# A change to a kernel

A Trainium2 kernel in raw Bass. Each change is traced through the code before it is run; then its result is given, and at the end why.

## The inputs

From the reference program:

~~~python
D_MODEL = 2048
BATCH = 1
SEQ = 256
DEPTH = 1
DEC_BATCH = 8
DEC_SEQ = 8
PAST_LEN = 256
PAGE_SIZE = 128
F32 = jnp.float32
N_META = 16
RMS_EPS = 1e-6
M_H = 4
M_DK = 128
M_DV = 256
M_CHUNK = 64
F_BIAS_INIT = 3.0
A_H = 8
A_DH = 128
IDX_H = 16
IDX_D = 64
TOPK_MAX = 256
Q_BLOCK = 128
REL_BUCKETS = 32
REL_MAX_DIST = 128
PEER_H = 8
PEER_DQ = 256
N_KEYS = 128
N_EXPERTS = N_KEYS * N_KEYS
PEER_TOPK = 16
PEER_BLOCK = 128
IN_SPLITS = (M_H * M_DK, M_H * M_DK, M_H * M_DV, M_H * M_DV, M_H, M_H,
             A_H * A_DH, A_H * A_DH, A_H * A_DH, IDX_H * IDX_D, IDX_D, IDX_H)
P_IN = sum(IN_SPLITS)
MIX = M_H * M_DV + A_H * A_DH
kernel_name = 'mlstm_dsa_peer_hybrid_step'
_drawn_inputs = setup_inputs
def setup_inputs(seed: int = 0) -> dict:
    key = jax.random.key(seed)
    ks = jax.random.split(key, 24)
    n_pages = PAST_LEN // PAGE_SIZE
    n_used = DEC_BATCH * n_pages
    n_pool = n_used + max(1, n_used // 4)
    def nrm(k, shape, s):
        return jax.random.normal(k, shape, F32) * s
    page_table = jax.random.permutation(ks[8], n_pool)[:n_used].reshape(DEC_BATCH, n_pages).astype(jnp.int32)
    return {
        'x_prompt': nrm(ks[0], (BATCH, SEQ, D_MODEL), 1.0),
        'x_sample': nrm(ks[1], (DEC_BATCH, DEC_SEQ, D_MODEL), 1.0),
        'cache_k': nrm(ks[2], (DEPTH, n_pool, PAGE_SIZE, A_H, A_DH), 1.0),
        'cache_v': nrm(ks[3], (DEPTH, n_pool, PAGE_SIZE, A_H, A_DH), 1.0),
        'cache_kidx': nrm(ks[4], (DEPTH, n_pool, PAGE_SIZE, IDX_D), 1.0),
        'state_C': nrm(ks[5], (DEPTH, DEC_BATCH, M_H, M_DK, M_DV), 0.1),
        'state_n': nrm(ks[6], (DEPTH, DEC_BATCH, M_H, M_DK), 0.1),
        'state_m': nrm(ks[7], (DEPTH, DEC_BATCH, M_H), 1.0),
        'page_table': page_table,
        'meta_tokens': nrm(ks[9], (N_META, D_MODEL), 1.0),
        'rel_bias': nrm(ks[10], (REL_BUCKETS, A_H), 0.5),
        'final_norm_g': 1.0 + nrm(ks[11], (D_MODEL,), 0.02),
        'norm1_g': 1.0 + nrm(ks[12], (DEPTH, D_MODEL), 0.02),
        'w_in': nrm(ks[13], (DEPTH, D_MODEL, P_IN), D_MODEL ** -0.5),
        'b_i': nrm(ks[14], (DEPTH, M_H), 0.1),
        'b_f': F_BIAS_INIT + nrm(ks[15], (DEPTH, M_H), 0.1),
        'mh_norm_g': 1.0 + nrm(ks[16], (DEPTH, M_H * M_DV), 0.02),
        'w_out': nrm(ks[17], (DEPTH, MIX, D_MODEL), MIX ** -0.5),
        'norm2_g': 1.0 + nrm(ks[18], (DEPTH, D_MODEL), 0.02),
        'peer_wq': nrm(ks[19], (DEPTH, D_MODEL, PEER_H * PEER_DQ), D_MODEL ** -0.5),
        'peer_k1': nrm(ks[20], (DEPTH, PEER_H, N_KEYS, PEER_DQ // 2), (PEER_DQ // 2) ** -0.5),
        'peer_k2': nrm(ks[21], (DEPTH, PEER_H, N_KEYS, PEER_DQ // 2), (PEER_DQ // 2) ** -0.5),
        'peer_u': nrm(ks[22], (DEPTH, N_EXPERTS, D_MODEL), D_MODEL ** -0.5),
        'peer_v': nrm(ks[23], (DEPTH, N_EXPERTS, D_MODEL), PEER_H ** -0.5),
    }
def setup_inputs(seed=0):
    import zlib
    import numpy as np
    out = dict(_drawn_inputs(seed))
    spreads = {}
    factors = {'final_norm_g': 8.423, 'b_f': 8.0, 'mh_norm_g': 3.107, 'norm2_g': 3.274}
    for name, (base, spread) in spreads.items():
        noise = np.random.default_rng([zlib.crc32(name.encode()), seed]).standard_normal(out[name].shape)
        drawn = base * np.exp(spread * noise) if base else spread * noise
        out[name] = __import__('jax').numpy.asarray(drawn.astype(out[name].dtype))
    for name, factor in factors.items():
        out[name] = (out[name] * factor).astype(out[name].dtype)
    return out
~~~

## The kernel

This version passes the check below. Parts that the changes do not touch are left out, as marked.

~~~python
from contextlib import ExitStack
import numpy as np
import concourse.bass as bass
from concourse import mybir
ALU = mybir.AluOpType
ACT = mybir.ActivationFunctionType
F32 = mybir.dt.float32
I32 = mybir.dt.int32
U32 = mybir.dt.uint32
FR = mybir.dt.float32r
AX_X = mybir.AxisListType.X
P = 128
D = 2048
KC = D // P
META, SEQ, SB, ST = 16, 256, 8, 8
TP = META + SEQ
TS = SB * ST
T = TP + TS
N = SEQ + TS
MH, DK, DV = 4, 128, 256
AH, DH = 8, 128
IH, ID = 16, 64
# ... lines 23 to 25 left out
KS = PAST + ST
# ... lines 27 to 35 left out
C_IG, C_FG = 3072, 3076
C_AQ, C_AK, C_AV, C_IQ, C_IK, C_IW = 3080, 4104, 5128, 6152, 7176, 7240
J_MQ, J_MK, J_MV, J_MO, J_AQ, J_AK, J_AV, J_IQ = 0, 4, 8, 16, 24, 32, 40, 48
NJ = 56
TILES = NJ + 2
# ... lines 41 to 50 left out
BTW = 400
RW = 528
# ... lines 53 to 56 left out
SEEN = (META + P, TP)
SINCE = (0, 112, 240)
SCORE_AT = (0, 256, 400, 416)
SAMPLE_ORDER = (0, 4, 1, 5, 2, 6, 3, 7)
SAMPLE_BANK = {0: 0, 1: 0, 4: 1, 5: 1, 2: 2, 3: 2, 6: 3, 7: 3}
HD = 1024
HSTEPS = 6
# ... lines 64 to 71 stand in the diff
    nf = np.maximum(rel, 1).astype(np.float32)
    scale = np.float32(np.log(128 / half))
    large = half + (np.log(nf / np.float32(half)).astype(np.float32) / scale * np.float32(BUCKETS - half)).astype(np.int32)
    return np.where(rel < half, rel, np.minimum(large, BUCKETS - 1))
def constants():
    p = np.arange(P)
    out = {}
    out["ident"] = np.eye(P)
    out["ones"] = np.ones((P, P))
    out["iota"] = np.tile(np.arange(P), (P, 1))
    s = np.arange(TP)
    out["causal_p"] = np.stack([np.where(s[None] <= META + 128 * i + p[:, None], 0, NEG) for i in range(2)], 1).reshape(P, -1)
    t = META + np.arange(SEQ)
    out["decay_p"] = np.stack([np.where(c + p[:, None] <= t[None], 0, NEG) for c, _ in NAT[:3]], 1).reshape(P, -1)
    r = np.arange(TS)
    same = r[:, None] // ST == r[None] // ST
    out["decay_s"] = np.where(same & (r[:, None] <= r[None]), 0, NEG)
# ... lines 89 to 95 stand in the diff
    out["pick_b"] = out["pick_b"].reshape(TS, -1)
    out["flip"] = np.eye(P)[::-1]
    out["flip_t"] = np.kron(np.eye(AH), np.eye(ST)[::-1])
    out["bucket_hot"] = np.arange(BUCKETS)[:, None] == bucket_of(271 - np.arange(RW))[None]
    at, packed, col = {}, [], 0
    for name, a in out.items():
        at[name] = (col, a.shape)
        packed.append(np.pad(a.astype(np.float32), ((0, P - a.shape[0]), (0, 0))))
        col += a.shape[1]
    return at, np.concatenate(packed, 1)
def plan_jobs():
# ... lines 107 to 116 left out
    early += [(("wcol",), 4)] + [(("ix", *divmod(k, IH)), 4 + (k + 1) % 4) for k in range(2 * IH)]
# ... lines 118 to 151 left out
def build(nc, a, o, consts, const_at):
# ... lines 153 to 155 left out
    def at(name, offset, shape, dt=F32):
        return nc.alloc_sbuf_tensor_at(name, shape, dt, offset=base + offset, align_bytes=4)
    def sem(name):
        return ctx.enter_context(nc.semaphore(name))
# ... lines 160 to 187 left out
    def tail_sync(sp, out, load_values):
# ... lines 189 to 209 left out
        def broadcast(dst, src, done):
            sp.dma_start(dst[:], bass.AP(tensor=src.tensor, offset=src.offset, ap=[[0, P], [1, D]])).then_inc(S[done], 16)
# ... lines 212 to 389 left out
    def weight_high(act, n):
# ... lines 391 to 393 left out
        nc.scalar.copy(wfh[n % NH][:], raw_row(n)[:]).then_inc(S["wk_hi"], 1)
# ... lines 395 to 397 left out
    def tail_scalar(act, link):
# ... lines 399 to 411 left out
        def one_gelu(r):
# ... lines 413 to 423 left out
            if r not in APART:
# ... lines 425 to 428 left out
                src = ident if t < 2 else ident2[:]
                nc.scalar.activation(diag[n % ND][:, 0:COLS[t]], src, ACT.Copy, scale=dot).then_inc(S["diag_done"], 1)
# ... lines 431 to 437 left out
        def project(g, beside):
# ... lines 439 to 470 left out
            for t in tiles:
                for q in range(4):
                    if g:
                        evacuate(("xt", t, q), x2T[t][:, 4 * q:4 * q + 4, :])
                    else:
                        b = take(act, ("xt", 0, q))
                        nc.scalar.copy(lh[:, 4 * q:4 * q + 4, :], b[:].rearrange("p (n w) -> p n w", n=4)).then_inc(S["lhs_hi"], 1)
# ... lines 478 to 537 left out
    def tail_vector(dve, link):
# ... lines 539 to 551 left out
        def head_step(t, h, u):
# ... lines 553 to 569 left out
            else:
                key_of(1)
                nc.vector.scalar_tensor_tensor(expert[t][:, PK * h:PK * h + PK], slot[:, 0, :], float(NK), slot[:, 1, :], ALU.mult, ALU.add).then_inc(S["e_done"], 1)
# ... lines 573 to 575 left out
        def halves():
# ... lines 577 to 579 left out
            for n in range(2):
                half = slice(TS * n, TS * n + TS)
# ... lines 582 to 584 left out
        def row_mean(t):
# ... lines 586 to 588 left out
            nc.vector.tensor_scalar(ssq[0:w, 0:1], yst[0:w, 0:1], 1.0 / D, EPS, ALU.mult, ALU.add).then_inc(S["sums_ms"], 1)
        def row_out(t):
# ... lines 591 to 594 left out
            for d in range(4):
                part = slice(512 * d, 512 * d + 512)
                ins = nc.vector.scalar_tensor_tensor(h1[t][0:w, part], accs[t][d][0:w, :], yst[0:w, 1:2], gf[0:w, part], ALU.mult, ALU.mult)
                if t == 2 or d == 3:
                    ins.then_inc(S["y_done"], 1)
        def one_dot(r):
# ... lines 601 to 603 left out
            nc.vector.tensor_tensor_reduce(u, u, x2n[t][:], 1.0, 0.0, ALU.mult, ALU.add, dots[t % 2][:, j:j + 1]).then_inc(S["dot_done"], 1)
        def apart(r):
# ... lines 606 to 609 left out
            nc.vector.scalar_tensor_tensor(h1[0][:], rows_in[r % NG][:, D:2 * D], dots[0][:, r:r + 1], h1[0][:], ALU.mult, ALU.add).then_inc(S["apart_done"], 1)
# ... lines 611 to 706 left out
    with ctx:
# ... lines 708 to 712 left out
        small = 7232
        PR = 29696
        CH = T * 4
        projT = at("projT", PR, [P, NJ, T])
        xnat = at("xnat", PR, [P, 3, D])
        WR = PR + NJ * CH
        wring = [at(f"wring{s}", WR + s * 16384, [P, KC, LD]) for s in range(2)]
# ... lines 720 to 722 left out
        NR = WR + 33024 + KC * CH
# ... lines 724 to 727 left out
        xnh = at("xnh", NR + 512, [P, KC, T], FR)
        xnl = at("xnl", WR + 33024, [P, KC, T], FR)
# ... lines 730 to 735 left out
            return c1[0:shape[0], c - NC0:c - NC0 + shape[1]]
        rows = 20992
        mrow = at("mrow", rows, [MH, T])
        rrow = at("rrow", rows + CH, [MH, T])
# ... lines 740 to 746 stand in the diff
        bcum = at("bcum", LATE + 2 * CH, [MH, T])
        li = at("li", LATE + 3 * CH, [MH, T])
        bhot = at("bhot", LATE + 5376, [BUCKETS, RW])
        brow = at("brow", LATE + 7488, [AH, RW])
        bt_raw = at("bt_raw", LATE + 9600, [P, AH, BTW])
        ikT = at("ikT", NR + 38400, [P, T])
# ... lines 753 to 757 left out
        wcol = at("wcol", 3968, [P, 2, IH])
# ... lines 759 to 764 left out
        bi = at("bi", small, [MH, 1])
        bf = at("bf", small + 4, [MH, 1])
        m0 = at("m0", small + 8, [MH, SB])
        pages = at("pages", small + 40, [1, SB * 2], I32)
        nrow = at("nrow", small + 104, [SB * MH, P])
        relb = at("relb", small + 616, [BUCKETS, AH])
        npr = at("npr", small + 648, [P, MH])
        nsa = at("nsa", small + 664, [P, SB * MH])
# ... lines 773 to 853 left out
        bank = [ctx.enter_context(nc.psum_tensor(f"bank{i}", [P, 512], F32)) for i in range(8)]
        accs = [bank[4:8], bank[0:4], bank[4:8]]
        rb_dram = nc.dram_tensor("rb_dram", (AH, RW), F32).ap()
        bank_free = [sem(f"bank_free{i}") for i in range(8)]
        mm_ready = sem("mm_ready")
        S = {n: sem(n) for n in (
            "const_in", "ki_sent", "v_sent", "m_sent", "small_in", "x_in0", "x_in1", "x_in2", "g1_in", "mean_done", "rms_done",
            "gate_rows", "bhot_in", "bt_in", "act_step", "vec_step", "square", "square_used",
            "rnorm_sqrt", "rnorm_done", "xn_done", "xnh_done", "xnl_done", "w_hi", "w_lo", "w_in0", "w_in1",
            "proj_mm", "proj_lo", "proj_hi", "gates", "gates_ln", "rows_done", "rows_exp",
# ... lines 864 to 874 left out
        def take(eng, key):
            eng.wait_ge(mm_ready, JOB[key] + 1)
            return bank[HOME[key]]
        def give(ins, key):
            return ins.then_inc(bank_free[HOME[key]], 1)
        def evacuated(eng, key):
            eng.wait_ge(bank_free[HOME[key]], TURN[key] + 1)
        def banks_idle(eng, key, which=range(8)):
            for b in which:
                n = sum(1 for k in JOB if HOME[k] == b and JOB[k] <= JOB[key])
# ... lines 885 to 895 stand in the diff
        block = ctx.enter_context(nc.Block())
        outs_sent = [0]
        @block.sync
        def _(sp):
            def out(dst, src):
                outs_sent[0] += 1
# ... lines 902 to 910 stand in the diff
                    dst, src = wring[b % 2][:], a["w_in"][0].rearrange("(k p) n -> p k n", p=P)[:, :, col:col + LD]
                sp.dma_start(dst, src).then_inc(S[f"w_in{b % 2}"], 16)
            sp.dma_start(c0[:], consts[:, 0:NC0]).then_inc(S["const_in"], 16)
            xp, xs, mt = a["x_prompt"][0], a["x_sample"].rearrange("b t d -> (b t) d"), a["meta_tokens"]
            sp.dma_start(xnat[0:META, 0, :], mt).then_inc(S["x_in0"], 16)
            sp.dma_start(xnat[META:P, 0, :], xp[0:P - META]).then_inc(S["x_in0"], 16)
            g = a["norm1_g"][0]
            sp.dma_start(g1[:], bass.AP(tensor=g.tensor, offset=g.offset, ap=[[0, P], [1, D]])).then_inc(S["g1_in"], 16)
            sp.dma_start(xnat[:, 1, :], xp[P - META:2 * P - META]).then_inc(S["x_in1"], 16)
            sp.dma_start(xnat[0:META, 2, :], xp[2 * P - META:SEQ]).then_inc(S["x_in2"], 16)
            sp.dma_start(xnat[META:META + TS, 2, :], xs).then_inc(S["x_in2"], 16)
# ... lines 922 to 927 left out
            sp.dma_start(bi[:], a["b_i"].rearrange("a h -> h a")).then_inc(S["small_in"], 16)
            sp.dma_start(bf[:], a["b_f"].rearrange("a h -> h a")).then_inc(S["small_in"], 16)
# ... lines 930 to 942 left out
            src = bass.AP(tensor=rb_dram.tensor, offset=rb_dram.offset, ap=[[1, P], [RW, AH], [1, BTW]])
            sp.dma_start(bt_raw[:], src).then_inc(S["bt_in"], 16)
            for h in range(AH):
                src = bass.AP(tensor=rb_dram.tensor, offset=rb_dram.offset + RW * h + 8, ap=[[1, ST], [1, KS]])
                sp.dma_start(bs_raw[ST * h:ST * h + ST], src).then_inc(S["bt_in"], 16)
# ... lines 948 to 965 left out
            def rows_out(name, i, c=None):
                c0_, w_ = NAT[i]
                if i < 3:
                    dst = o[f"{name}_prompt"][0, 0]
                    dst = dst.rearrange("t h d -> t (h d)") if name != "kidx" else dst
                    dst = dst[c0_:c0_ + w_]
                else:
                    dst = o[f"{name}_sample"][0].rearrange("b t h d -> (b t) (h d)") if name != "kidx" \
                        else o[f"{name}_sample"][0].rearrange("b t d -> (b t) d")
                if c is not None:
                    dst = dst[:, c:c + 512]
# ... lines 977 to 1000 left out
            sp.dma_start(o["m_prompt"][0].rearrange("a h -> h a"), mrow[:, TP - 1:TP], allow_slow_non_contiguous=True).then_inc(S["m_sent"], 16)
            sp.dma_start(o["m_sample"][0].rearrange("b h -> h b"),
                         mrow[:, TP:T].rearrange("h (b t) -> h b t", t=ST)[:, :, ST - 1], allow_slow_non_contiguous=True).then_inc(S["m_sent"], 16)
# ... lines 1004 to 1029 left out
        def _(pe):
            def open_bank(key):
                if TURN[key]:
                    pe.wait_ge(bank_free[HOME[key]], TURN[key])
                return bank[HOME[key]]
            def close(mm):
                mm.then_inc(mm_ready, 1)
            def flip(out_, in_, rows):
                return pe.transpose(out_, in_, ident[0:rows, 0:rows])
            def index_step(i, h):
                e = ID * (h % 2)
                t0 = META + P * i
                b = open_bank(("ix", i, h))
                close(pe.matmul(b[:, 0:SEEN[i]], projT[e:e + ID, J_IQ + h // 2, t0:t0 + P], ikT[e:e + ID, 0:SEEN[i]], start=True, stop=True))
            def weight_tile(n):
                w, t0 = tile_width(n), tile_tokens(n)
# ... lines 1046 to 1053 stand in the diff
                    pe.wait_ge(S["gate_rows"], 1)
                for k in range(KC):
                    pe.matmul(dst_, hi[:, k, :], xnh[:, k, t0:T], start=(k == 0), stop=False)
                    pe.matmul(dst_, hi[:, k, :], xnl[:, k, t0:T], start=False, stop=False)
                    mm = pe.matmul(dst_, lo[:, k, :], xnh[:, k, t0:T], start=False, stop=(k == KC - 1))
                mm.then_inc(S["proj_mm"], 1)
            def head_rows(h):
# ... lines 1061 to 1065 left out
                pe.matmul(b[:, 0:N], sel, rrow[:, META:T], start=True, stop=True)
                close(pe.matmul(b[:, N:N + TS], sel, wrow[:, TP:T], start=True, stop=True))
                b = open_bank(("mS", h))
                for j in range(3):
                    c, w = NAT[j]
                    pe.matmul(b[0:w, SCORE_AT[j]:SCORE_AT[j] + SEQ - SINCE[j]], projT[:, J_MK + h, c:c + w], projT[:, J_MQ + h, META + SINCE[j]:TP], start=True, stop=True)
                close(pe.matmul(b[0:TS, SCORE_AT[3]:SCORE_AT[3] + TS], projT[:, J_MK + h, TP:T], projT[:, J_MQ + h, TP:T], start=True, stop=True))
                for f in range(2):
                    b = open_bank(("nV", h, f))
                    for j, (c, w) in enumerate(NAT):
                        mm = flip(b[0:w, j * P:(j + 1) * P], projT[:, J_MV + 2 * h + f, c:c + w], P)
# ... lines 1077 to 1112 left out
            def head_turns(h):
# ... lines 1114 to 1120 left out
                for i in range(2):
                    evacuated(pe, ("mN", h, i))
                    for c in range(2):
                        mm = flip(b[:, (2 * c + i) * P:(2 * c + i + 1) * P], hnorm[i][:, c * P:(c + 1) * P], P)
# ... lines 1125 to 1127 left out
                for c in range(2):
                    flip(b[:, c * TS:(c + 1) * TS], hnormS[:, c * P:(c + 1) * P], TS)
# ... lines 1130 to 1132 left out
            for i, (_, w) in enumerate(XTILES):
                pe.wait_ge(S["xn_done"], i + 1)
                for q in range(4):
                    b = open_bank(("x", i, q))
                    for c in range(4):
                        mm = flip(b[:, c * w:(c + 1) * w], xnat[0:w, i, (4 * q + c) * P:(4 * q + c + 1) * P], w)
                    close(mm)
# ... lines 1140 to 1146 stand in the diff
                        close(pe.matmul(open_bank(("bt", h))[:, 0:BTW], const("flip"), bt_raw[:, h, :], start=True, stop=True))
                if n == HEAD_FIRST - 2:
                    b = open_bank(("cols",))
                    pe.wait_ge(S["rows_done"], 1)
                    pe.wait_ge(S["rows_exp"], 1)
                    for j, (c, w) in enumerate(NAT):
                        mm = flip(b[0:w, MH * j:MH * j + MH], crow[:, c:c + w], MH)
                    for j, (c, w) in enumerate(NTILES):
                        mm = flip(b[0:w, 16 + MH * j:16 + MH * j + MH], erow[:, META + c:META + c + w], MH)
                    close(mm)
                    close(flip(open_bank(("n0",))[:, 0:SB * MH], nrow[:], SB * MH))
                    pe.wait_ge(S["head_zero"], 1)
                if HEAD_FIRST <= n < HEAD_FIRST + 4 * MH:
                    (head_rows, head_sums, head_states, head_turns)[(n - HEAD_FIRST) % 4]((n - HEAD_FIRST) // 4)
# ... lines 1161 to 1167 stand in the diff
                        index_step(*divmod(k, IH))
                weight_tile(n)
                if n == 1:
                    b = open_bank(("gcols",))
                    pe.wait_ge(S["small_in"], 16 * SMALL_LOADS)
                    close(flip(b[:, 0:56], grow[:], 56))
# ... lines 1174 to 1177 left out
            for n in range(TILES - 4, TILES):
# ... lines 1179 to 1181 left out
            for i, (c, w) in enumerate(NAT):
                mm = flip(b[0:w, ID * i:ID * i + ID], ikT[0:ID, c:c + w], ID)
            close(mm)
            for i, (c, w) in enumerate(NAT):
                for q, j in ((2, J_AV), (3, J_AV + 4), (4, J_AK), (5, J_AK + 4)):
                    b = open_bank(("nat", i, q))
                    for n in range(4):
                        mm = flip(b[0:w, n * P:(n + 1) * P], projT[:, j + n, c:c + w], P)
# ... lines 1190 to 1255 left out
            for q in range(SB + 2):
# ... lines 1257 to 1276 left out
                if q == SB:
                    b = open_bank(("sQ",))
                    close(flip(b[0:TS, 0:AH * ST], newS[:], AH * ST))
# ... lines 1280 to 1284 left out
            tail_tensor(pe, open_bank, close, flip)
        @block.scalar
        def _(act):
# ... lines 1288 to 1298 left out
            def token_high(i):
                c, w = XTILES[i]
                for q in range(4):
                    b = take(act, ("x", i, q))
# ... lines 1303 to 1320 stand in the diff
            def index_relu(i, h):
                k = i * IH + h
                if k >= 3:
                    act.wait_ge(S["relu_used"], k - 2)
                b = take(act, ("ix", i, h))
                give(nc.scalar.activation(relu[k % 3][:, 0:SEEN[i]], b[:, 0:SEEN[i]], ACT.Relu), ("ix", i, h))
            def head_decay(h):
                for f in range(2):
                    b = take(act, ("nV", h, f))
                    nc.scalar.copy(mv_nat[:, 0:2, P * f:P * f + P], b[:, 0:2 * P].rearrange("p (j e) -> p j e", j=2))
                    nc.scalar.copy(mv_nat[0:META, 2, P * f:P * f + P], b[0:META, 2 * P:3 * P])
                    give(nc.scalar.copy(mv_nat[0:TS, 3, P * f:P * f + P], b[0:TS, 3 * P:4 * P]), ("nV", h, f))
# ... lines 1333 to 1338 left out
                nc.scalar.mul(dlast[:], gated[:, :, SEQ - 1], scale_k).then_inc(S["decay_done"], 1)
                act.wait_ge(S["decay_raw"], 2 * h + 2)
                nc.scalar.activation(decayS[:], decayS[:], ACT.Exp).then_inc(S["decay_done"], 1)
            def head_squares(h):
                b = take(act, ("nK", h))
                nc.scalar.mul(mk_nat[:], b[0:TS, 3 * P:4 * P], scale_k).then_inc(S["mk_copied"], 1)
# ... lines 1345 to 1351 left out
                b = bank[HOME["nK", h]]
# ... lines 1353 to 1356 left out
                give(ins, ("nK", h))
# ... lines 1358 to 1360 left out
            nc.scalar.activation(rms1[:, 5:6], ident[:, 0:1], ACT.Sqrt)
            row_square(0)
            row_square(1)
            token_high(0)
# ... lines 1365 to 1374 stand in the diff
                        index_relu(*divmod(k, IH))
                if n == 4:
                    act.wait_ge(S["gates"], 1)
                    link(nc.scalar.activation(tmp[:], tmp[:], ACT.Exp, scale=-1.0))
                    nc.scalar.activation(tmp[:], tmp[:], ACT.Ln, bias=1.0).then_inc(S["gates_ln"], 1)
                elif n == 9:
                    act.wait_ge(S["rows_done"], 1)
                    nc.scalar.activation(erow[:], mrow[:], ACT.Exp, scale=-1.0)
                    nc.scalar.activation(wrow[:, TP:T], wrow[:, TP:T], ACT.Exp).then_inc(S["rows_exp"], 1)
                elif HEAD_FIRST < n <= HEAD_FIRST + 4 * MH and (n - HEAD_FIRST) % 4 == 1:
# ... lines 1385 to 1387 left out
                elif HEAD_FIRST < n <= HEAD_FIRST + 4 * MH and (n - HEAD_FIRST) % 4 == 2:
                    head_squares((n - HEAD_FIRST - 2) // 4)
                elif n == 38:
                    name, count = evacuated_by(2 + SLOTS.index(J_MO + 7))
                    act.wait_ge(S[name], count)
                    link(nc.scalar.activation(projT[:, J_MO:J_MO + 8, META:T], projT[:, J_MO:J_MO + 8, META:T], ACT.Sigmoid))
            b = take(act, ("natki",))
            for i, (_, w) in enumerate(NAT):
                ins = nc.scalar.copy(nki[0:w, i, :], b[0:w, ID * i:ID * i + ID])
            give(ins, ("natki",))
            for i, (_, w) in enumerate(NAT):
                for q in (4, 5):
                    b = take(act, ("nat", i, q))
                    give(nc.scalar.copy(natk[2 * i + q % 2][0:w, :], b[0:w, :]), ("nat", i, q))
# ... lines 1402 to 1425 left out
            nc.scalar.copy(lh[:], mixA[:]).then_inc(S["lhs_hi"], 1)
            for q in range(SB + 1):
# ... lines 1428 to 1431 left out
                if q:
# ... lines 1433 to 1436 left out
                    give(nc.scalar.copy(pz[:, 0:2, :, TS - ST:TS], b[:, 0:2 * AH * ST].rearrange("p (n h t) -> p n h t", n=2, h=AH)), ("sP", n))
# ... lines 1438 to 1440 left out
            give(nc.scalar.copy(outS[:], b[:]), ("sO",))
            weight_high(act, 2)
            b = take(act, ("sT2",))
            give(nc.scalar.copy(mixC[:, AH:2 * AH, :], b[:].rearrange("p (h t) -> p h t", h=AH)), ("sT2",))
            tail_scalar(act, link)
        @block.gpsimd
        def _(pool):
# ... lines 1448 to 1456 left out
            for h in range(MH):
                pool.wait_ge(S["decay_done"], 2 * h + 2)
                pool.wait_ge(S["mk_copied"], h + 1)
# ... lines 1460 to 1466 stand in the diff
            for n in range(2):
                rows_ = slice(ID * n, ID * n + ID)
                for c in range(IH // 2):
                    ins = nc.gpsimd.tensor_copy(iqz[rows_, :, (2 * c + n) * ST:(2 * c + n + 1) * ST],
                                                projT[rows_, J_IQ + c, TP:T].rearrange("p (b t) -> p b t", t=ST))
# ... lines 1472 to 1480 left out
            nc.gpsimd.tensor_copy(kiT[:, :, PAST:KS], ikT[:, TP:T].rearrange("p (b t) -> p b t", t=ST)).then_inc(S["iqz_done"], 1)
# ... lines 1482 to 1492 left out
        def _(dve):
# ... lines 1494 to 1498 left out
            def row_scale(i):
# ... lines 1500 to 1502 left out
                nc.vector.tensor_scalar(r, r, 1.0 / D, EPS, ALU.mult, ALU.add).then_inc(S["mean_done"], 1)
# ... lines 1504 to 1507 left out
            def token_low(i):
                c, w = XTILES[i]
                for q in range(4):
                    b = take(dve, ("x", i, q))
                    dve.wait_ge(S["xnh_done"], 4 * i + q + 1)
                    give(nc.vector.tensor_tensor(xnl[:, 4 * q:4 * q + 4, c:c + w], b[:, 0:4 * w].rearrange("p (n w) -> p n w", n=4),
# ... lines 1514 to 1532 stand in the diff
            def scans(spans):
                for c, w, start in spans:
                    nc.vector.tensor_tensor_scan(bcum[:, c:c + w], lf[:, c:c + w], tmp[:, c:c + w], 0.0, ALU.add, ALU.add)
                    ins = nc.vector.tensor_tensor_scan(mrow[:, c:c + w], lf[:, c:c + w], li[:, c:c + w], start, ALU.add, ALU.max)
                link(ins)
            def gate_rows():
                link(nc.vector.tensor_tensor(rrow[:], bcum[:], mrow[:], ALU.subtract))
                nc.vector.tensor_tensor(crow[:], li[:], bcum[:], ALU.subtract)
                nc.vector.tensor_tensor(wrow[:, TP:T].rearrange("h (b t) -> h b t", t=ST), rrow[:, TP:T].rearrange("h (b t) -> h b t", t=ST),
                                        m0[:].rearrange("h (b a) -> h b a", a=1).to_broadcast([MH, SB, ST]), ALU.add).then_inc(S["rows_done"], 1)
            def index_sum(i, h):
                evacuated(dve, ("ix", i, h))
                k = i * IH + h
                w = SEEN[i]
                if h == 0:
                    ins = nc.vector.tensor_scalar(keep[i][:, 0:w], relu[k % 3][:, 0:w], wcol[:, i, 0:1], None, ALU.mult)
                else:
                    ins = nc.vector.scalar_tensor_tensor(keep[i][:, 0:w], relu[k % 3][:, 0:w], wcol[:, i, h:h + 1], keep[i][:, 0:w], ALU.mult, ALU.add)
                ins.then_inc(S["relu_used"], 1)
                dve.wait_ge(S["relu_used"], k + 1)
            def best_eight(i, n):
                causal = const("causal_p")[:, i * TP:i * TP + SEEN[i]]
                scores = keep[i][:, 0:SEEN[i]]
                if n == 0:
                    link(nc.vector.tensor_tensor(scores, scores, causal, ALU.add))
# ... lines 1558 to 1563 left out
            def head_decay(h):
                b = take(dve, ("mR", h))
                for j in range(3):
                    w = NAT[j][1]
                    since = SINCE[j]
                    ins = nc.vector.scalar_tensor_tensor(gated[0:w, j, since:SEQ], b[0:w, since:SEQ], ccol[0:w, j, h:h + 1],
                                                         mask[0:w, j * SEQ + since:(j + 1) * SEQ], ALU.add, ALU.add)
                ins.then_inc(S["decay_raw"], 1)
                nc.vector.scalar_tensor_tensor(decayS[:], b[0:TS, SEQ:N], ccol[0:TS, 3, h:h + 1], const("decay_s"), ALU.add, ALU.add).then_inc(S["decay_raw"], 1)
# ... lines 1573 to 1584 left out
            def head_norm(h):
# ... lines 1586 to 1590 left out
                nc.vector.scalar_tensor_tensor(hst[:, 3:6], hst[:, 3:6], 1.0 / DV, hst[:, 6:9], ALU.mult, ALU.add).then_inc(S["var"], 1)
                dve.wait_ge(S["rms"], h + 1)
                link(nc.vector.reciprocal(hst[:, 9:12], hst[:, 3:6]))
                for i in range(2):
                    give(nc.vector.tensor_scalar(hnorm[i][:], b[i][:, 0:DV], hst[:, 9 + i:10 + i], None, ALU.mult), ("mN", h, i))
                give(nc.vector.tensor_scalar(hnormS[:], b[2][0:TS, 0:DV], hst[0:TS, 11:12], None, ALU.mult), ("sN", h))
            def head_states(h):
                for g, pair in enumerate(((0, 1), (4, 5), (2, 3), (6, 7))):
                    b = take(dve, ("sC", h, g))
                    for q in pair:
                        ins = nc.vector.scalar_tensor_tensor(C0[:, q, 0:DV], C0[:, q, 0:DV], abc[:, q:q + 1], b[:, DV * (q % 2):DV * (q % 2) + DV], ALU.mult, ALU.add)
                    give(ins, ("sC", h, g))
            def head_turns(h):
# ... lines 1604 to 1607 left out
                give(nc.vector.tensor_copy(cout[:], b[:, 0:DV]), ("mC", h))
                b = take(dve, ("mT", h))
                give(nc.vector.tensor_copy(projT[:, J_MV + 2 * h:J_MV + 2 * h + 2, META:TP], b[:].rearrange("p (c t) -> p c t", c=2)), ("mT", h))
                b = take(dve, ("sT", h))
                state_n = nsa[:].rearrange("p (b h) -> p b h", b=SB)[:, :, h]
                nc.vector.tensor_copy(projT[:, J_MV + 2 * h:J_MV + 2 * h + 2, TP:T], b[:, 0:2 * TS].rearrange("p (c t) -> p c t", c=2))
                link(nc.vector.tensor_tensor(state_n, n0[:, :, h], abc[:], ALU.mult))
                give(nc.vector.tensor_tensor(state_n, state_n, b[:, 2 * TS:2 * TS + SB], ALU.add), ("sT", h))
            row_scale(0)
            row_scale(1)
            token_low(0)
# ... lines 1619 to 1628 stand in the diff
                    give(nc.vector.tensor_copy(gcol[:], b[:, 0:56]), ("gcols",))
                    for c in range(2):
                        b = take(dve, ("bias", c))
                        give(nc.vector.tensor_copy(brow[:, c * (RW // 2):(c + 1) * (RW // 2)], b[0:AH, 0:RW // 2]), ("bias", c))
                elif n == 3:
                    gate_inputs()
                elif n == 5:
                    dve.wait_ge(S["gates_ln"], 1)
                    link(nc.vector.scalar_tensor_tensor(lf[:], mrow[:], 0.0, tmp[:], ALU.min, ALU.subtract))
                    link(nc.vector.memset(tmp[:], 0.0))
                    scans([(0, TP, 0.0)])
                elif n == 6:
                    scans([(TP + ST * q, ST, m0[:, q:q + 1]) for q in range(SB)])
                elif n == 7:
                    gate_rows()
                elif 10 < n <= 10 + AH // 2:
                    for h in (2 * (n - 11), 2 * (n - 11) + 1):
                        b = take(dve, ("bt", h))
                        give(nc.vector.tensor_copy(bt[:, h, :], b[:, 0:BTW]), ("bt", h))
                elif 48 <= n < 56:
                    if n == 48:
                        dve.wait_ge(S["act_step"], 2)
                    slot_ = projT[:, J_MO + n - 48, META:T]
                    link(nc.vector.tensor_scalar(slot_, slot_, gcol[:, n:n + 1], None, ALU.mult))
                elif n == HEAD_FIRST - 1:
# ... lines 1654 to 1660 left out
                    give(ins, ("cols",))
                    b = take(dve, ("n0",))
                    give(nc.vector.tensor_copy(n0[:], b[:, 0:SB * MH].rearrange("p (b h) -> p b h", b=SB)), ("n0",))
                    for name in ("cols", "n0"):
                        evacuated(dve, (name,))
                    dve.wait_ge(S["head_zero"], 1)
                elif HEAD_FIRST < n <= HEAD_FIRST + 4 * MH:
# ... lines 1668 to 1674 stand in the diff
                        index_sum(*divmod(k, IH))
# ... lines 1676 to 1682 stand in the diff
            for i, (_, w) in enumerate(NAT):
                for q in (2, 3):
                    b = take(dve, ("nat", i, q))
                    give(nc.vector.tensor_copy(av_nat[0:w, i, (q - 2) * 512:(q - 1) * 512], b[0:w, :]), ("nat", i, q))
            b = take(dve, ("bs",))
            give(nc.vector.tensor_copy(biasS[:], b[0:AH * ST, 0:KS]), ("bs",))
# ... lines 1689 to 1693 left out
            give(nc.vector.tensor_copy(nout[:], b[0:SB * MH, P:2 * P]), ("nout",))
            for i in range(2):
                if i:
                    dve.wait_ge(S["iqz_zero"], 1)
                    b = take(dve, ("wrep",))
                    give(nc.vector.tensor_tensor(n_block(wz), b[:, 0:TS].rearrange("p (b t) -> p b t", t=ST),
# ... lines 1700 to 1729 left out
            nc.vector.tensor_tensor(keepS[:], keepS[:], const("causal_s"), ALU.add).then_inc(S["keepS_done"], 1)
# ... lines 1731 to 1750 left out
            for h in range(AH):
                ins = nc.vector.tensor_tensor(pzn[:, h, :].rearrange("p (n t) -> p n t", t=ST),
                                              b[0:TS, ST * h:ST * h + ST].rearrange("p (a t) -> p a t", a=1).to_broadcast([TS, SB, ST]),
                                              same8[:].rearrange("p (n a) -> p n a", a=1).to_broadcast([TS, SB, ST]), ALU.mult)
            give(ins, ("sQ",))
# ... lines 1756 to 1761 left out
OUTS = [("y_prompt", (1, SEQ, D)), ("y_sample", (SB, ST, D)),
        ("k_prompt", (1, 1, TP, AH, DH)), ("v_prompt", (1, 1, TP, AH, DH)), ("kidx_prompt", (1, 1, TP, ID)),
        ("C_prompt", (1, 1, MH, DK, DV)), ("n_prompt", (1, 1, MH, DK)), ("m_prompt", (1, 1, MH)),
        ("k_sample", (1, SB, ST, AH, DH)), ("v_sample", (1, SB, ST, AH, DH)), ("kidx_sample", (1, SB, ST, ID)),
        ("C_sample", (1, SB, MH, DK, DV)), ("n_sample", (1, SB, MH, DK)), ("m_sample", (1, SB, MH))]
def kernel(**inputs):
# ... lines 1768 to 1771 left out
    for name in INS:
        arrays[f"in_{name}"] = np.ascontiguousarray(inputs[name])
        if name in ("cache_k", "cache_kidx", "peer_k1", "peer_k2", "peer_u", "peer_v"):
            continue
        dt = mybir.dt.from_np(arrays[f"in_{name}"].dtype)
        a[name] = nc.dram_tensor(f"in_{name}", arrays[f"in_{name}"].shape, dt, kind="ExternalInput").ap()
    for name, shape in OUTS:
# ... lines 1779 to 1788 stand in the diff
    a["peer_uv"] = nc.dram_tensor("in_peer_uv", arrays["in_peer_uv"].shape, F32, kind="ExternalInput").ap()
    arrays["in_keys_t"] = np.ascontiguousarray(arrays.pop("in_cache_k")[0].transpose(0, 3, 2, 1))
    kidx = arrays.pop("in_cache_kidx")[0].transpose(0, 2, 1)
    arrays["in_kidx_t"] = np.ascontiguousarray(np.concatenate([kidx, kidx], 1))
    for name in ("keys_t", "kidx_t"):
        a[name] = nc.dram_tensor(f"in_{name}", arrays[f"in_{name}"].shape, F32, kind="ExternalInput").ap()
    keys = np.stack([arrays.pop("in_peer_k1")[0], arrays.pop("in_peer_k2")[0]], 1)
    arrays["in_keys"] = np.ascontiguousarray(keys.transpose(3, 0, 1, 2).reshape(P, 2 * PH * NK))
# ... lines 1797 to 1803 left out
~~~

## The check

Each version is built for the chip and then run in the instruction-level simulator with its race detector on. The run must end, and the outputs must be finite and agree with the reference within bounds. A version can fail by a data race, a semaphore race, a deadlock, NaN or inf, wrong values, a read of memory that it has not written, or a refusal by the build. The simulator fills memory that was never written with NaN and refuses most reads of bytes that still belong to an earlier tile. The race detector takes semaphore waits and drains, with what follows from them, as order. Queue order serves between TensorE's matmuls and transposes, except in the row-tile case below; on another engine it does not order a compute instruction's write after an earlier compute instruction's read, whatever the distance. It also counts as data races, when nothing orders them, two engines on one PSUM bank and 32-partition quadrant, reads included; two matmuls from different row tiles of one tiling mode into one bank and quadrant; and two Pool instructions in which different Q7 cores both read or both write the same 16 partitions, the cores being counted from each operand's start partition. A wait on an engine's compute instruction covers its earlier compute instructions. Most reads of SBUF or PSUM bytes last written under another tensor's name are refused, padding included.

## Change 1, to the kernel above

~~~diff
--- before.py
+++ after.py
@@ -64,8 +64,8 @@
 POINTS_B = 2 * KC + 3 + 4 + 2 * KC + 1 + 8
 LD = 256
 SMALL_LOADS = 11
-SM_W = (128, 80)
-SM = 208
+SM = 100
+IROWS = MH + IH
 def bucket_of(rel):
     rel = np.maximum(rel, 0)
     half = BUCKETS // 2
@@ -89,7 +89,7 @@
     ks = np.arange(KS)
     out["causal_s"] = np.where(ks[None] <= PAST + (r % ST)[:, None], 0, NEG)
     out["head_row"] = (np.arange(MH)[:, None, None] == np.arange(MH)[None, :, None]).repeat(P, 2).reshape(MH, -1)
-    out["spread_h"] = np.arange(IH)[:, None] == (p // ST)[None]
+    out["spread_h"] = np.arange(IROWS)[:, None] - MH == (p // ST)[None]
     out["same_t"] = (p % ST)[:, None] == np.tile(np.arange(ST), SB)[None]
     ht = np.arange(AH * ST)
     out["pick_b"] = ((r // ST)[:, None, None] == np.arange(SB)[None, :, None]) & ((r % ST)[:, None, None] == (ht % ST)[None, None])
@@ -740,7 +740,7 @@
         crow = at("crow", rows + 2 * CH, [MH, T])
         wrow = at("wrow", rows + 3 * CH, [MH, T])
         erow = at("erow", rows + 4 * CH, [MH, T])
-        iwT = at("iwT", rows + 5 * CH, [IH, T])
+        iwT = at("iwT", rows + 5 * CH, [IROWS, T])
         LATE = PR + 42112
         lf = at("lf", LATE, [MH, T])
         tmp = at("tmp", LATE + CH, [MH, T])
@@ -885,11 +885,11 @@
                 if n > 0:
                     eng.wait_ge(bank_free[b], n)
         def tile_width(n):
-            return SM_W[n] if n < 2 else P
+            return SM if n == 1 else P
         def tile_tokens(n):
             return META if n >= 2 and SLOTS[n - 2] in NO_META else 0
         def evacuated_by(n):
-            return ("proj_lo", 2 * (n // 4) + n % 4 + 1) if n % 4 < 2 else ("proj_hi", 2 * (n // 4) + n % 4 - 1)
+            return ("proj_lo", 2 * (n // 4) + n % 4) if n % 4 < 2 else ("proj_hi", 2 * (n // 4) + n % 4 - 1)
         scale_k = float(DK) ** -0.5
         scale_a = float(DH) ** -0.5
         scale_i = float(ID) ** -0.5 * float(IH) ** -0.5
@@ -902,9 +902,9 @@
                 sp.dma_start(dst, src).then_inc(S["out_sent"], 16)
             def load_block(b):
                 if b >= 2:
-                    sp.wait_ge(S["proj_mm"], 2 * (b - 1))
+                    sp.wait_ge(S["proj_mm"], 2 * b - 3)
                 if b == 0:
-                    dst, src = wring[0][:, :, 0:SM], a["w_small"].rearrange("(k p) n -> p k n", p=P)
+                    dst, src = wring[0][:, :, P:P + SM], a["w_small"].rearrange("(k p) n -> p k n", p=P)
                 else:
                     j = SLOTS[2 * (b - 1)]
                     col = C_MQ + P * j if j < J_AQ else C_AQ + P * (j - J_AQ)
@@ -1046,8 +1046,8 @@
                 dst_ = bank[n % 4][0:w, t0:T]
                 lo = wl[n // 2 % 2][:, :, P * (n % 2):P * (n % 2) + w]
                 hi = wh[n % 2][:, :, 0:w]
-                pe.wait_ge(S["w_lo"], n + 1)
-                if n >= 4:
+                pe.wait_ge(S["w_lo"], n)
+                if n > 4:
                     name, count = evacuated_by(n - 4)
                     pe.wait_ge(S[name], count)
                 if n == 5:
@@ -1140,7 +1140,7 @@
             for i in range(3):
                 for q in range(4):
                     evacuated(pe, ("x", i, q))
-            for n in range(TILES):
+            for n in range(1, TILES):
                 if 10 <= n < 10 + AH // 2:
                     pe.wait_ge(S["bt_in"], 16 * (1 + AH))
                     for h in (2 * (n - 10), 2 * (n - 10) + 1):
@@ -1161,7 +1161,7 @@
                 if n == IX_FIRST:
                     b = open_bank(("wcol",))
                     for i in range(2):
-                        mm = flip(b[:, IH * i:IH * i + IH], iwT[:, META + P * i:META + P * i + P], IH)
+                        mm = flip(b[:, IROWS * i:IROWS * i + IROWS], iwT[:, META + P * i:META + P * i + P], IROWS)
                     close(mm)
                 if IX_FIRST <= n < IX_FIRST + IH:
                     for k in (2 * (n - IX_FIRST), 2 * (n - IX_FIRST) + 1):
@@ -1303,18 +1303,18 @@
                     nc.scalar.copy(xnh[:, 4 * q:4 * q + 4, c:c + w], b[:, 0:4 * w].rearrange("p (n w) -> p n w", n=4)).then_inc(S["xnh_done"], 1)
             def high(n):
                 b, w = n // 2, tile_width(n)
-                if n % 2 == 0:
+                if n == 1 or n % 2 == 0:
                     act.wait_ge(S[f"w_in{b % 2}"], 16 * (b // 2 + 1))
-                if n >= 2:
-                    act.wait_ge(S["proj_mm"], n - 1)
+                if n > 2:
+                    act.wait_ge(S["proj_mm"], n - 2)
                 nc.scalar.copy(wh[n % 2][:, :, 0:w], wring[b % 2][:, :, P * (n % 2):P * (n % 2) + w]).then_inc(S["w_hi"], 1)
             def tile_out(n):
-                act.wait_ge(S["proj_mm"], n + 1)
+                act.wait_ge(S["proj_mm"], n)
                 t0 = tile_tokens(n)
-                if n == 0:
-                    ins = nc.scalar.copy(ikT[:], bank[0][:, 0:T])
-                elif n == 1:
-                    ins = nc.scalar.mul(iwT[:], bank[1][64:64 + IH, 0:T], scale_i)
+                if n == 1:
+                    for half in range(2):
+                        nc.scalar.copy(ikT[ID * half:ID * half + ID, :], bank[1][0:ID, 0:T])
+                    ins = nc.scalar.mul(iwT[:], bank[1][ID:ID + IROWS, 0:T], scale_i)
                 else:
                     ins = nc.scalar.copy(projT[:, SLOTS[n - 2], t0:T], bank[n % 4][:, t0:T])
                 ins.then_inc(S["proj_lo"], 1)
@@ -1365,10 +1365,10 @@
             row_square(2)
             token_high(1)
             token_high(2)
-            for n in range(TILES + 2):
+            for n in range(1, TILES + 2):
                 if n < TILES:
                     high(n)
-                if n >= 2 and (n - 2) % 4 < 2:
+                if n > 2 and (n - 2) % 4 < 2:
                     tile_out(n - 2)
                 if IX_FIRST < n <= IX_FIRST + IH:
                     for k in (2 * (n - 1 - IX_FIRST), 2 * (n - 1 - IX_FIRST) + 1):
@@ -1460,7 +1460,7 @@
                 keys_ = mk_nat[:].rearrange("p (a k) -> p a k", a=1).to_broadcast([TS, SB, DK])
                 ends = decayS[:].rearrange("p (b t) -> p b t", t=ST)[:, :, ST - 1:ST].to_broadcast([TS, SB, DK])
                 nc.gpsimd.tensor_tensor(kwz[:], keys_, ends, ALU.mult).then_inc(S["kwz_done"], 1)
-            pool.wait_ge(S["proj_mm"], TILES)
+            pool.wait_ge(S["proj_mm"], TILES - 1)
             nc.gpsimd.memset(wz[:], 0.0)
             nc.gpsimd.memset(iqz[:], 0.0).then_inc(S["iqz_zero"], 1)
             pool.wait_ge(S["iqz_zero"], 1)
@@ -1514,19 +1514,19 @@
                                                  xnh[:, 4 * q:4 * q + 4, c:c + w].bitcast(F32), ALU.subtract), ("x", i, q))
             def low(n):
                 w = tile_width(n)
-                dve.wait_ge(S["w_hi"], n + 1)
+                dve.wait_ge(S["w_hi"], n)
                 part = slice(P * (n % 2), P * (n % 2) + w)
                 ring = n // 2 % 2
                 nc.vector.tensor_tensor(wl[ring][:, :, part], wring[ring][:, :, part], wh[n % 2][:, :, 0:w].bitcast(F32), ALU.subtract).then_inc(S["w_lo"], 1)
             def tile_out(n):
-                dve.wait_ge(S["proj_mm"], n + 1)
+                dve.wait_ge(S["proj_mm"], n)
                 t0 = tile_tokens(n)
                 nc.vector.tensor_copy(projT[:, SLOTS[n - 2], t0:T], bank[n % 4][:, t0:T]).then_inc(S["proj_hi"], 1)
             def gate_inputs():
                 b = bank[1]
-                dve.wait_ge(S["proj_mm"], 2)
-                nc.vector.tensor_scalar(li[:], b[0:MH, 0:T], bi[:, 0:1], None, ALU.add)
-                nc.vector.tensor_scalar(mrow[:], b[32:32 + MH, 0:T], bf[:, 0:1], None, ALU.add).then_inc(S["gate_rows"], 1)
+                dve.wait_ge(S["proj_lo"], 1)
+                nc.vector.tensor_scalar(li[:], b[ID:ID + MH, 0:T], bi[:, 0:1], None, ALU.add)
+                nc.vector.tensor_scalar(mrow[:], b[96:96 + MH, 0:T], bf[:, 0:1], None, ALU.add).then_inc(S["gate_rows"], 1)
                 dve.wait_ge(S["gate_rows"], 1)
                 link(nc.vector.tensor_scalar(tmp[:], mrow[:], -1.0, None, ALU.mult))
                 nc.vector.tensor_tensor(tmp[:], tmp[:], mrow[:], ALU.max).then_inc(S["gates"], 1)
@@ -1619,10 +1619,10 @@
             row_scale(2)
             token_low(1)
             token_low(2)
-            for n in range(TILES + 2):
+            for n in range(1, TILES + 2):
                 if n < TILES:
                     low(n)
-                if n >= 2 and (n - 2) % 4 >= 2:
+                if n > 2 and (n - 2) % 4 >= 2:
                     tile_out(n - 2)
                 if n == 2:
                     b = take(dve, ("gcols",))
@@ -1668,7 +1668,7 @@
                     (head_decay, head_norm, head_states, head_turns)[(n - HEAD_FIRST - 1) % 4]((n - HEAD_FIRST - 1) // 4)
                 if n == IX_FIRST:
                     b = take(dve, ("wcol",))
-                    give(nc.vector.tensor_copy(wcol[:], b[:, 0:2 * IH].rearrange("p (i h) -> p i h", i=2)), ("wcol",))
+                    give(nc.vector.tensor_copy(wcol[:], b[:, 0:2 * IROWS].rearrange("p (i h) -> p i h", i=2)[:, :, MH:IROWS]), ("wcol",))
                     evacuated(dve, ("wcol",))
                 if IX_FIRST < n <= IX_FIRST + IH:
                     for k in (2 * (n - 1 - IX_FIRST), 2 * (n - 1 - IX_FIRST) + 1):
@@ -1676,7 +1676,7 @@
                 top = n - 1 - IX_FIRST - IH // 2
                 if 0 < top <= 2 * (TOPK_P // 8):
                     best_eight(*divmod(top - 1, TOPK_P // 8))
-            dve.wait_ge(S["proj_mm"], TILES)
+            dve.wait_ge(S["proj_mm"], TILES - 1)
             for c, w in NTILES:
                 nc.vector.tensor_tensor(mix[c // P][:, 0:AH, :], projT[:, J_MV:J_MV + AH, META + c:META + c + w],
                                         projT[:, J_MO:J_MO + AH, META + c:META + c + w], ALU.mult).then_inc(S["mix_done"], 1)
@@ -1779,10 +1779,10 @@
         o[name] = nc.dram_tensor(f"out_{name}", shape, F32, kind="ExternalOutput").ap()
     w = arrays["in_w_in"][0]
     small = np.zeros((D, SM), w.dtype)
-    small[:, 0:ID] = small[:, ID:2 * ID] = w[:, C_IK:C_IK + ID]
-    small[:, P:P + MH] = w[:, C_IG:C_IG + MH]
-    small[:, P + 32:P + 32 + MH] = w[:, C_FG:C_FG + MH]
-    small[:, P + 64:P + 64 + IH] = w[:, C_IW:C_IW + IH]
+    small[:, 0:ID] = w[:, C_IK:C_IK + ID]
+    small[:, ID:ID + MH] = w[:, C_IG:C_IG + MH]
+    small[:, ID + MH:ID + MH + IH] = w[:, C_IW:C_IW + IH]
+    small[:, 96:96 + MH] = w[:, C_FG:C_FG + MH]
     arrays["in_w_small"] = small
     a["w_small"] = nc.dram_tensor("in_w_small", small.shape, F32, kind="ExternalInput").ap()
     arrays["in_peer_uv"] = np.concatenate([arrays.pop("in_peer_u")[0], arrays.pop("in_peer_v")[0]], 1)
~~~

### Trace

1. The hunks in order.
- Constants: `SM = 100`, `IROWS = 20`; `SM_W` goes.
- `spread_h` grows to 20 rows, the first 4 zero; column offsets are unchanged.
- `iwT` grows to 20 partitions, same bytes per partition.
- `tile_width`: tile 1 is 100 wide. `evacuated_by`: the `proj_lo` count drops by 1.
- `load_block`: `proj_mm` wait becomes `2b-3`; block 0 lands in `wring[0][:, :, 128:228]`.
- `weight_tile`: `w_lo >= n`; the evacuation wait starts at n = 5.
- The PE loop starts at 1.
- `wcol` flips: 20 rows into columns 0:20 and 20:40.
- ScalarE `high` and `tile_out`: counts drop by 1; tile 1 gives two `ikT` copies from `bank[1][0:64]` and `iwT` from `bank[1][64:84]`.
- The ScalarE loop starts at 1.
- Pool waits `proj_mm >= TILES - 1`.
- VectorE `low`, `tile_out`: counts drop by 1. `gate_inputs` waits on `proj_lo >= 1` and reads partitions 64:68 and 96:100.
- The VectorE loop starts at 1; the `wcol` copy takes columns 4:20 of each 20; the final wait is `TILES - 1`.
- Host: `small` holds ik 0:64, ig 64:68, iw 68:84, fg 96:100.

2. Counts. With tile 0 gone, `proj_mm`, `w_hi` and `w_lo` each equal n after tile n and end at 57 = `TILES - 1`. So `pe.wait_ge(S["w_lo"], n)`, `dve.wait_ge(S["w_hi"], n)` and both `tile_out` waits name tile n itself. Pool and VectorE end on 57, which is reached.

3. Slot `wh[n % 2]`. `high(3)` overwrites `wh[1]`, last read by tile 1, and waits `proj_mm >= 1`. `high(30)` waits 28; `high(57)` waits 55. That matmul itself followed `w_lo`, so `low(n-2)`'s read of the slot is covered. `high(2)` is now the first writer of `wh[0]` and follows `high(1)` on ScalarE, the place in the queue that tile 0 held, one step later.

4. Ring. Block b holds tiles 2b and 2b+1. Block 2 overwrites `wring[0]`, now used by tile 1 alone: wait 2·2−3 = 1. Block 3 waits 3 (tiles 2, 3); block 28 waits 53, the last tile of block 26. Are unwritten columns read? `high(1)` and `low(1)` use `P * 1 : P * 1 + 100` = 128:228, exactly what the DMA wrote; 0:128 is untouched until block 2. `high(1)` now carries `w_in0 >= 16`, which tile 0 used to carry. The DMA moves 100 contiguous elements per run on both sides.

5. `evacuated_by`. `proj_lo` is incremented by tiles 1, 4, 5, 8, 9, …, giving 1, 2, 3, 4, 5. The formula gives n=1: 1; n=4: 2; n=5: 3; n=8: 4; n=57: 28+1 = 29, and tile 57 is the 29th. Tile 4 is the first projection into bank 0 and needs only the `("x", i, q)` evacuations before the loop. Tile 5 waits `proj_lo >= 1` and `gate_rows >= 1`. The `proj_hi` branch is unchanged.

6. Bank 1, ScalarE against VectorE. The Trainium skill, "PSUM — Partial Sum Buffer", states that two engines on one bank and 32-partition quadrant collide, reads included. ScalarE now reads quadrants 0, 1 and 2; VectorE reads 64:68 (quadrant 2) and 96:100 (quadrant 3). Do they meet in quadrant 2? `dve.wait_ge(S["proj_lo"], 1)` waits on the `iwT` multiply, the last of the three ScalarE reads, and a wait on a compute instruction covers its engine's earlier compute instructions. That multiply followed `proj_mm >= 1`, so the matmul is covered as well.

7. Can that new wait close a cycle? ScalarE issues `high(1)`, `high(2)`, `high(3)`, then `tile_out(1)`, needing only `proj_mm >= 1`. Tile 1 needs `low(1)`. VectorE reaches `gate_inputs` at n = 3 after `low(3)`, which needs `high(3)`. The `gcols` flip still follows tile 1 on PE. In the printed lines, nothing ScalarE waits for before `tile_out(1)` depends on `gate_inputs`.

8. Order of the bias read. `bi` and `bf` arrive on `small_in`; PE waits on it before the `gcols` flip, which VectorE takes at n = 2, ahead of `gate_inputs` at n = 3. This chain survives the change.

9. Operand legality. The matmul writes `bank[1][0:100, 0:336]` from partition 0. Columns 84:96 of `small` are zero, so partitions 84:96 are written and finite. The ScalarE copy for half 1 reads partitions 0:64 and writes `ikT[64:128]`: both ranges are 64 wide and start on a multiple of 64. Whether a builder check limits such a shift, the Trainium skill does not say; a shift of 64 appears in the old `iwT` line, in the other direction. The multiply reads 20 partitions from 64, inside one quadrant. `tensor_scalar(mrow[:], b[96:100], bf[:, 0:1])` has one PSUM tensor input starting on a quadrant boundary and one SBUF pointer scalar. The Trainium skill, "VectorE: DVE Perf Modes", lists the start-partition refusal for SBUF inputs of two-tensor instructions, and the hang for two SBUF tensor inputs; this instruction has neither form. The start at 96 and the upward shift remain a modest build risk.

10. Neighbours on ScalarE. The two `ikT` copies write disjoint partitions, and the multiply writes `iwT`. None reads what another writes. The increment on the last covers both copies for readers ordered behind `proj_lo`. `ikT` at `NR + 38400` is first written at n = 3 instead of n = 2, later than before.

11. Values. `iwT` rows 0:4 are scaled ig, rows 4:20 scaled iw, all 336 columns written. The flip takes `iwT[:, 128 columns]` with `ident[0:20, 0:20]` into columns 20i:20i+20. The copy views 40 columns as [2, 20] and keeps 4:20, shape [128, 2, 16], matching `wcol`. Both halves of `ikT` hold ik, as the doubled weights gave before. `li` takes ig from 64:68 and `mrow` takes fg from 96:100, in agreement with `small`.

12. `spread_h`. Row r is one where r − 4 equals `p // 8`, in 0..15; rows 0:4 are zero and cancel the finite ig rows. `const` slices by the recorded shape, so it yields 20 rows. The matmul that uses it for `("wrep",)` is left out, so its `iwT` slice is not checked here.

13. Growth of `iwT`. Partitions 16:20 at bytes 20992 + 5·1344 = 27712 to 29056 lie below `PR` = 29696. No printed tensor starts in that range; some allocations are left out.

14. Weighing. Every shifted count agrees when run by hand, the ring reads match the DMA, and no fault follows from the printed lines. The riskiest new access is VectorE's read of `b[64:68]` in the quadrant ScalarE reads for `iwT`, closed by `dve.wait_ge(S["proj_lo"], 1)`. What remains possible is a refusal of the partition-shifted operands, then a stale count in omitted lines. The version is expected to pass.

Verdict before the run: it passes the check (chance of passing: 77 in 100).

### Result

The version passed the check. It also gave the right result on a Trainium2 chip.

## Why change 1 passed

A near version failed with a data race:

~~~text
PsumBankConflict: PSUM bank conflict (core 0): DVE READ(bank1) and the earlier Activation READ(bank1) both use PSUM bank 1, partitions 64-95, and nothing orders them: the earlier instruction is Activation instruction #25 and engine DVE is only synchronized with Activation instructions through #22.
Prior Instruction I-7793 : ACT Activation out=[dt.float32@iwT_75_set:[[336, 20], [1, 336]]] in=[dt.float32@bank1_set+32768:[[512, 20], [1, 336]], 0, 0.03125, 0] func=ActivationFunctionType.Identity  update:S[proj_lo]++1
[cut]
~~~

From that version to this one:

~~~diff
--- before.py
+++ after.py
@@ -1525,5 +1525,5 @@
             def gate_inputs():
                 b = bank[1]
-                dve.wait_ge(S["proj_mm"], 1)
+                dve.wait_ge(S["proj_lo"], 1)
                 nc.vector.tensor_scalar(li[:], b[ID:ID + MH, 0:T], bi[:, 0:1], None, ALU.add)
                 nc.vector.tensor_scalar(mrow[:], b[96:96 + MH, 0:T], bf[:, 0:1], None, ALU.add).then_inc(S["gate_rows"], 1)
~~~

The tightest spot is PSUM bank 1 after tile 1. The change packs ig into partitions 64:68 and iw into 68:84. ScalarE's `nc.scalar.mul(iwT[:], bank[1][ID:ID + IROWS, 0:T], scale_i)` reads 64:84 and VectorE's `b[ID:ID + MH, 0:T]` reads 64:68, both in quadrant 64-95. The deciding rule comes from the Trainium skill, "PSUM — Partial Sum Buffer": two engines on one bank and quadrant at once collide, reads included. The message applies the same rule.

In the kernel before the change, a wait on `proj_mm` was enough. ScalarE read 64:80 and VectorE read 0:4 and 32:36, so they shared no quadrant.

The near version has `dve.wait_ge(S["proj_mm"], 1)`, which orders VectorE behind the matmul only. Its message names bank 1, partitions 64-95, and the prior instruction I-7793, which writes `iwT` over 20 partitions with scale 0.03125 and increments `proj_lo`. VectorE was synchronized with Activation only through #22, while the multiply is #25. The VectorE instruction is not printed; it is likely the `li` read.

`dve.wait_ge(S["proj_lo"], 1)` waits on that multiply, which is the first increment of `proj_lo` now that tile 0 is gone. It covers the two `ikT` copies before it and, through ScalarE's own wait, the matmul.

The trace in hindsight. Step 6 decided it: it found the shared quadrant 64-95 of bank 1 and the `proj_lo >= 1` wait, and the near version's message concerns that same bank and quadrant.

The result settles step 9's doubt: the build accepts the read of `b[96:96 + MH, 0:T]` and the ScalarE copy from partitions 0:64 into `ikT` 64:128, and the chip run gave the right result. It also settles step 14's doubt about a stale count in omitted lines.

Steps 7, 12 and 13 rested partly on left-out lines: the omitted waits ahead of `tile_out(1)`, the `("wrep",)` matmul and the unprinted allocations.

To carry over. When a change repacks several outputs into new partitions of one PSUM bank, list each engine's reads by 32-partition quadrant. Where two engines now share a quadrant, check that the later one waits on the earlier reader's semaphore, not only on the matmul's.
